# A change to a kernel

A Trainium2 kernel in Tile. Each change is traced through the code before it is run; then its result is given, and at the end why.

## The inputs

From the reference program:

~~~python
D_MODEL = 1024
BATCH = 1
SEQ = 1024
DEPTH = 1
HEAD_DIM = 64
MIX_WIDTH = D_MODEL
A_HEADS = (MIX_WIDTH // 2) // HEAD_DIM
A_KV_HEADS = 2
A_GROUP = A_HEADS // A_KV_HEADS
B_HEADS = (MIX_WIDTH // 2) // HEAD_DIM
WINDOW = 128
BLOCK = 128
D_FF = 4 * D_MODEL
EPS = 1e-6
A_Q_W = A_HEADS * HEAD_DIM
A_KV_W = A_KV_HEADS * HEAD_DIM
B_W = B_HEADS * HEAD_DIM
IN_SPLITS = tuple(np.cumsum([A_Q_W, A_KV_W, A_KV_W, B_W, B_W, B_W]).tolist())
IN_WIDTH = A_Q_W + 2 * A_KV_W + 3 * B_W + B_HEADS
kernel_name = "hybrid_swa_sinks_fox_sqrelu"
_drawn_inputs = setup_inputs
def setup_inputs(seed: int = 0) -> dict:
    key = jax.random.key(seed)
    ks = jax.random.split(key, 14)
    f32 = jnp.float32
    x = jax.random.normal(ks[0], (BATCH, SEQ, D_MODEL), f32)
    attn_norm_g = 1.0 + 0.02 * jax.random.normal(ks[1], (D_MODEL,), f32)
    w_in = jax.random.normal(ks[2], (D_MODEL, IN_WIDTH), f32) * D_MODEL ** -0.5
    b_forget = 2.0 + 0.5 * jax.random.normal(ks[3], (B_HEADS,), f32)
    q_norm_a = 1.0 + 0.02 * jax.random.normal(ks[4], (HEAD_DIM,), f32)
    k_norm_a = 1.0 + 0.02 * jax.random.normal(ks[5], (HEAD_DIM,), f32)
    sink_logits = 0.5 * jax.random.normal(ks[6], (A_HEADS,), f32)
    q_norm_b = 1.0 + 0.02 * jax.random.normal(ks[7], (HEAD_DIM,), f32)
    k_norm_b = 1.0 + 0.02 * jax.random.normal(ks[8], (HEAD_DIM,), f32)
    w_out = jax.random.normal(ks[9], (MIX_WIDTH, D_MODEL), f32) * MIX_WIDTH ** -0.5
    mlp_norm_g = 1.0 + 0.02 * jax.random.normal(ks[10], (D_MODEL,), f32)
    w_up = jax.random.normal(ks[11], (D_MODEL, D_FF), f32) * D_MODEL ** -0.5
    w_down = jax.random.normal(ks[12], (D_FF, D_MODEL), f32) * D_FF ** -0.5
    return {"x": x, "attn_norm_g": attn_norm_g, "w_in": w_in, "b_forget": b_forget,
            "q_norm_a": q_norm_a, "k_norm_a": k_norm_a, "sink_logits": sink_logits,
            "q_norm_b": q_norm_b, "k_norm_b": k_norm_b, "w_out": w_out,
            "mlp_norm_g": mlp_norm_g, "w_up": w_up, "w_down": w_down}
def setup_inputs(seed=0):
    import zlib
    import numpy as np
    out = dict(_drawn_inputs(seed))
    spreads = {}
    factors = {'attn_norm_g': 4.898,
     'q_norm_a': 8.0,
     'k_norm_a': 8.0,
     'q_norm_b': 8.0,
     'k_norm_b': 8.0,
     'mlp_norm_g': 8.97,
     'sink_logits': 8.0}
    for name, (base, spread) in spreads.items():
        noise = np.random.default_rng([zlib.crc32(name.encode()), seed]).standard_normal(out[name].shape)
        drawn = base * np.exp(spread * noise) if base else spread * noise
        out[name] = __import__('jax').numpy.asarray(drawn.astype(out[name].dtype))
    for name, factor in factors.items():
        out[name] = (out[name] * factor).astype(out[name].dtype)
    return out
~~~

## The kernel

This version passes the check below.

~~~python
import math
from contextlib import ExitStack, nullcontext
import concourse.bass as bass
import concourse.tile as tile
from concourse import mybir
from concourse._compat import with_exitstack
F32 = mybir.dt.float32
F32R = mybir.dt.float32r
BF16 = mybir.dt.bfloat16
AF = mybir.ActivationFunctionType
ALU = mybir.AluOpType
AX = mybir.AxisListType
PSUM = bass.MemoryType.PSUM
P = 128
D = 1024
S = 1024
KT = D // P
NT = S // P
HD = 64
NH = 8
FF = 4096
NF = FF // P
NJ = NF // 2
EPS = 1e-6
WN = 392
NW = 7
NWARM = 8
HPO = 8000
HPA = 5000
NU = 4
NS = 4
DEPTH = 2
ORDER_B = (0, 2, 1, 3)
ORDER_END = (1, 3, 0, 2)
PACE = (
    0, 0, 0, 0, 0, 0, 8, 10,
    9, 10, 11, 12, 13, 14, 15, 16,
    19, 20, 21, 22, 23, 24, 25, 26,
    27, 28, 29, 30, 31, 32, 33, 34,
    36, 38, 39, 41, 42, 43, 45, 46,
)
BIG = 1e30
@with_exitstack
def hybrid_layer(
    ctx: ExitStack,
    tc: tile.TileContext,
    xT: bass.AP,
    x: bass.AP,
    vecs: bass.AP,
    w_a0: bass.AP,
    w_a1: bass.AP,
    w_b: bass.AP,
    w_o: bass.AP,
    w_u: bass.AP,
    w_d: bass.AP,
    yT: bass.AP,
):
    nc = tc.nc
    def mm(out, lhsT, rhs, start, stop):
        return nc.tensor.matmul(out, lhsT, rhs, start=start, stop=stop)
    def split(hi, lo, src, hi_eng, lo_eng):
        if hi_eng is nc.scalar:
            hi_eng.copy(hi, src)
        else:
            hi_eng.tensor_copy(hi, src)
        lo_eng.tensor_tensor(out=lo, in0=src, in1=hi.bitcast(F32), op=ALU.subtract)
    def rsqrt(pool, out, t, shape, tag):
        r0 = pool.tile(shape, F32, tag=tag + "r0", name="r0")
        u = pool.tile(shape, F32, tag=tag + "u", name="u")
        nc.scalar.activation(r0, t, AF.Ln)
        nc.scalar.activation(r0, r0, AF.Exp, scale=-0.5)
        nc.vector.tensor_tensor(out=u, in0=r0, in1=r0, op=ALU.mult)
        nc.vector.tensor_tensor(out=u, in0=u, in1=t, op=ALU.mult)
        nc.vector.tensor_scalar(
            out=u, in0=u, scalar1=-0.5, scalar2=1.5, op0=ALU.mult, op1=ALU.add
        )
        nc.vector.tensor_tensor(out=out, in0=r0, in1=u, op=ALU.mult)
    cp = ctx.enter_context(tc.tile_pool(name="cp", bufs=1))
    ident = cp.tile([P, P], F32, name="ident")
    nc.gpsimd.memset(ident, 0.0)
    nc.gpsimd.affine_select(
        out=ident, in_=ident, pattern=[[-1, P]], compare_op=ALU.not_equal,
        fill=1.0, base=0, channel_multiplier=1,
    )
    ident_b = cp.tile([P, P], BF16, name="ident_b")
    nc.vector.tensor_copy(ident_b, ident)
    ones1 = cp.tile([P, 1], F32, name="ones1")
    nc.vector.memset(ones1, 1.0)
    vt = cp.tile([P, 36], F32, name="vt")
    nc.scalar.dma_start(vt, vecs)
    nc.scalar.preload_act_table_set("natural_log_exp_and_others")
    ga, gm, vec, bfb, snk = (
        vt[:, a:b] for a, b in ((0, 8), (8, 16), (16, 20), (20, 28), (28, 36))
    )
    nsnk = cp.tile([P, NH], F32, name="nsnk")
    nc.vector.tensor_scalar_mul(nsnk, snk, -1.0)
    gqk = cp.tile([P, 2], F32, name="gqk")
    for i in range(2):
        nc.vector.tensor_tensor(
            out=gqk[:, i : i + 1], in0=vec[:, 2 * i : 2 * i + 1],
            in1=vec[:, 2 * i + 1 : 2 * i + 2], op=ALU.mult,
        )
    nc.vector.tensor_scalar_mul(gqk, gqk, -0.25 / math.sqrt(HD))
    rstd = cp.tile([P, NT], F32, name="rstd")
    ep2 = cp.tile([P, NT], F32, name="ep2")
    rqk = cp.tile([P, NT, 6], F32, name="rqk")
    mix_d = tc.dram_tile([KT, P, S], F32, name="mix_d")
    part_d = tc.dram_tile([KT, P, S], F32, name="part_d")
    h_d = tc.dram_tile([KT, P, S], F32, name="h_d")
    hid_d = tc.dram_tile([7, NJ, P, 512], F32, name="hid_d")
    c_d = tc.dram_tile([NH, S], F32, name="c_d")
    rd_d = tc.dram_tile([2 * NH, S], F32, name="rd_d")
    nm_a, dn_a = (cp.tile([P, NH, NT], F32, name=name) for name in ("nm_a", "dn_a"))
    dn_b = [cp.tile([P, 2, NT], F32, name=f"dn_b{i}") for i in range(2)]
    st_in = ExitStack()
    xg_p = st_in.enter_context(tc.tile_pool(name="xg_p", bufs=1, side="left"))
    xh = xg_p.tile([P, KT, S], F32R, name="xh")
    xl = xg_p.tile([P, KT, S], F32R, name="xl")
    wp = st_in.enter_context(tc.tile_pool(name="wp", bufs=1, side="left"))
    at = ExitStack()
    ap1 = at.enter_context(tc.tile_pool(name="ap1", bufs=1, side="right"))
    ap2 = at.enter_context(tc.tile_pool(name="ap2", bufs=1, side="right"))
    maskd = ap2.tile([P, P], F32, tag="mt", name="maskd", bufs=2)
    nc.gpsimd.memset(maskd, 0.0)
    nc.gpsimd.affine_select(
        out=maskd, in_=maskd, pattern=[[-1, P]], compare_op=ALU.is_ge,
        fill=BIG, base=0, channel_multiplier=1,
    )
    mask_b = cp.tile([P, P], BF16, name="mask_b")
    nc.vector.tensor_copy(mask_b, maskd)
    qk_t = lambda name: ap1.tile([P, NT, 384], F32, tag="qk", name=name, bufs=2)
    def w_tiles():
        return [
            wp.tile([P, WN], dt, tag=tag, name=tag, bufs=n)
            for tag, dt, n in (("wr", F32, 3), ("wh", F32R, 8), ("wl", F32R, 8))
        ]
    st0 = ExitStack()
    ps0 = st0.enter_context(tc.tile_pool(name="ps0", bufs=1, space=PSUM))
    qps = [ps0.tile([P, 512], F32, name=f"qps{t}") for t in range(NT)]
    warm = ap2.tile([P, 512], BF16, tag="u", name="warm", bufs=NU)
    nc.vector.memset(warm, 0.0)
    for _ in range(NWARM):
        mm(qps[7], warm[:, :P], warm, True, True)
    halves = [slice(c * 512, (c + 1) * 512) for c in range(2)]
    for k in range(KT):
        xr = ap2.tile([P, S], F32, tag="s", name="xr", bufs=NS)
        wr, wh, wl = w_tiles()
        nc.sync.dma_start(xr[:, halves[0]], xT[k * P : (k + 1) * P, halves[0]])
        nc.sync.dma_start(wr[:, :384], w_a0[:, k, :])
        nc.sync.dma_start(xr[:, halves[1]], xT[k * P : (k + 1) * P, halves[1]])
        split(wh[:, :384], wl[:, :384], wr[:, :384], nc.vector, nc.gpsimd if k else nc.vector)
        for cs in halves:
            nc.scalar.activation(xh[:, k, cs], xr[:, cs], AF.Copy, scale=ga[:, k : k + 1])
            nc.vector.scalar_tensor_tensor(
                out=xl[:, k, cs], in0=xr[:, cs], scalar=ga[:, k : k + 1],
                in1=xh[:, k, cs].bitcast(F32), op0=ALU.mult, op1=ALU.subtract,
            )
        passes = ((xh, wh), (xh, wl), (xl, wh))
        order = (
            [(t, j) for j in range(3) for t in range(NT)] if k == 0
            else [(t, j) for t in range(NT) for j in range(3)]
        )
        for t, j in order:
            x_, w_ = passes[j]
            mm(
                qps[t][:, :384], x_[:, k, t * P : (t + 1) * P], w_[:, :384],
                k == 0 and j == 0, k == KT - 1 and j == 2,
            )
    q0 = qk_t("q0")
    for t in range(NT):
        eng = (nc.vector.tensor_copy, nc.scalar.copy)[t % 2]
        eng(q0[:, t, :], qps[t][:, :384])
    st0.close()
    psa = ExitStack()
    pa = psa.enter_context(tc.tile_pool(name="pa", bufs=1, space=PSUM, reuse_waits="tile"))
    psd = ExitStack()
    pd = psd.enter_context(tc.tile_pool(name="pd", bufs=2, space=PSUM, reuse_waits="tile"))
    def load_w(src, n):
        his, los = [], []
        for k in range(KT):
            wr, wh, wl = w_tiles()
            nc.sync.dma_start(wr[:, :n], src[:, k, :])
            with tc.high_priority(offset=HPO):
                split(wh[:, :n], wl[:, :n], wr[:, :n], nc.scalar, nc.gpsimd)
            his.append(wh)
            los.append(wl)
        return his, los
    def proj(w, n, t):
        his, los = w
        ps = pd.tile([P, 512], F32, tag="pd", name="ps")
        tsl = slice(t * P, (t + 1) * P)
        for k in range(KT):
            mm(ps[:, :n], xh[:, k, tsl], his[k][:, :n], k == 0, False)
            mm(ps[:, :n], xh[:, k, tsl], los[k][:, :n], False, False)
            mm(ps[:, :n], xl[:, k, tsl], his[k][:, :n], False, k == KT - 1)
        return ps
    def qknorm(x, nh, tlo, thi, r=None):
        n = thi - tlo
        w = nh * HD
        sq = ap2.tile([P, 1024], F32, tag="sq", name="sq", bufs=1)
        sqv = sq[:, : n * w].rearrange("p (t c) -> p t c", t=n)
        xv = x[:, tlo:thi, :w]
        nc.gpsimd.tensor_tensor(out=sqv, in0=xv, in1=xv, op=ALU.mult)
        ss, r0, u = (
            ap2.tile([P, 16], F32, tag=tag, name=tag, bufs=2)[:, : n * nh]
            for tag in ("ss", "sr0", "su")
        )
        nc.vector.tensor_reduce(
            out=ss, in_=sq[:, : n * w].rearrange("p (g d) -> p g d", d=HD),
            axis=AX.X, op=ALU.add,
        )
        th = lambda a: a.rearrange("p (t h) -> p t h", h=nh)
        nc.vector.scalar_tensor_tensor(
            out=th(ss), in0=th(ss), scalar=1.0 / HD,
            in1=ep2[:, tlo:thi].unsqueeze(2).to_broadcast([P, n, nh]),
            op0=ALU.mult, op1=ALU.add,
        )
        nc.scalar.activation(r0, ss, AF.Ln)
        nc.scalar.activation(r0, r0, AF.Exp, scale=-0.5)
        nc.vector.tensor_tensor(out=u, in0=r0, in1=r0, op=ALU.mult)
        nc.vector.tensor_tensor(out=u, in0=u, in1=ss, op=ALU.mult)
        na = nh + (2 if r is not None else 0)
        if r is None:
            rv = ap2.tile([P, 16], F32, tag="r", name="r", bufs=2)[:, : n * nh]
            rv = th(rv)
        else:
            rv = r[:, tlo:thi, :]
        nc.vector.scalar_tensor_tensor(
            out=rv[:, :, :nh], in0=th(u), scalar=3.0, in1=th(r0),
            op0=ALU.subtract, op1=ALU.mult,
        )
        for t in range(n):
            xt = x[:, tlo + t, : na * HD].rearrange("p (h d) -> p h d", d=HD)
            nc.gpsimd.tensor_tensor(
                out=xt, in0=xt, in1=rv[:, t].unsqueeze(2).to_broadcast([P, na, HD]), op=ALU.mult
            )
    def split_v(src, name):
        v = ap1.tile([P, NT, P], F32R, tag="v", name=name, bufs=2)
        nc.vector.tensor_copy(v[:, :, :HD], src)
        nc.gpsimd.tensor_tensor(
            out=v[:, :, HD:], in0=src, in1=v[:, :, :HD].bitcast(F32), op=ALU.subtract
        )
        return v
    def q_split(hi, lo, src, gain):
        nc.scalar.activation(hi, src, AF.Copy, scale=gain)
        nc.vector.scalar_tensor_tensor(
            out=lo, in0=src, scalar=gain, in1=hi.bitcast(F32), op0=ALU.mult, op1=ALU.subtract
        )
    def turn(x, col, w, c, name):
        pt = pa.tile([P, 512], F32, tag="tr", name=name, bufs=2)
        for j in range(4):
            nc.tensor.transpose(
                pt[:w, j * P : (j + 1) * P], x[:, 4 * c + j, col : col + w], ident
            )
        return pt
    qa = {}
    rows_of = [slice(h * HD, (h + 1) * HD) for h in range(2)]
    def tiles_q_a(g, c):
        for j in range(2):
            qa[g, j, c] = ap2.tile([P, 2, 512], F32R, tag="q1", name=f"q1a{g}{j}", bufs=4)
    def make_q_a(g, c, j):
        x, col = (((q0, 0), (q3, 0)), ((q3, P), (q3, 2 * P)))[g][j]
        q1 = qa[g, j, c]
        pt = turn(x, col, P, c, "ptq")
        for h in range(2):
            r, ro = rows_of[h], rows_of[1 - h]
            q_split(q1[r, h, :], q1[ro, h, :], pt[r, :], gqk[r, 0:1])
    def make_q_b(x, p):
        q1 = [ap2.tile([P, S], F32R, tag="q1", name=f"q1b{p}{h}", bufs=4) for h in range(2)]
        for c in range(2):
            cs = slice(c * 512, (c + 1) * 512)
            pt = turn(x, 0, P, c, "ptq")
            for h in range(2):
                r, ro = rows_of[h], rows_of[1 - h]
                q_split(q1[h][r, cs], q1[h][ro, cs], pt[r, :], gqk[r, 1:2])
        return q1
    k2_of = [ap2.tile([P, S], F32R, name=f"k2z{i}") for i in range(2)]
    def k_split(k1, i, src, cs, both):
        r, ro = rows_of[i], rows_of[1 - i]
        nc.scalar.copy(k1[r, cs], src)
        nc.scalar.copy(k1[ro, cs], src)
        for rr in (r, ro) if both else (r,):
            nc.vector.tensor_tensor(
                out=k2_of[i][rr, cs], in0=src, in1=k1[r, cs].bitcast(F32), op=ALU.subtract
            )
    def make_k_a(x, col):
        k1 = [ap2.tile([P, S], F32R, tag="k1", name=f"k1a{g}", bufs=2) for g in range(2)]
        for c in range(2):
            cs = slice(c * 512, (c + 1) * 512)
            pt = turn(x, col, P, c, "ptk")
            for g in range(2):
                k_split(k1[g], g, pt[rows_of[g], :], cs, True)
        return k1
    def make_k_b(x, col, p, h):
        k1 = ap2.tile([P, S], F32R, tag="k1", name=f"k1b{p}{h}", bufs=2)
        if p == 0:
            nc.gpsimd.memset(k2_of[h][rows_of[1 - h], :].bitcast(F32), 0.0)
        for c in range(2):
            cs = slice(c * 512, (c + 1) * 512)
            pt = turn(x, col + h * HD, HD, c, "ptk")
            k_split(k1, h, pt[:HD, :], cs, False)
        return k1
    def evict_pt(pt, cols):
        hi = ap2.tile([P, 512], F32R, tag="pth", name="pth", bufs=2)
        lo = ap2.tile([P, 512], F32R, tag="ptl", name="ptl", bufs=2)
        nc.scalar.copy(hi[:, cols], pt[:, cols])
        nc.vector.tensor_tensor(
            out=lo[:, cols], in0=pt[:, cols], in1=hi[:, cols].bitcast(F32), op=ALU.subtract
        )
        return hi, lo
    wa1 = load_w(w_a1, 392)
    rt = cp.tile([P, NT], F32, name="rt")
    for t in range(NT):
        xq = ap2.tile([P, S], F32, tag="s", name="xq", bufs=NS)
        nc.sync.dma_start(xq, x[t * P : (t + 1) * P, :])
        nc.scalar.activation(xq, xq, AF.Square, accum_out=rt[:, t : t + 1])
    nc.vector.tensor_scalar(
        out=rt, in0=rt, scalar1=1.0 / D, scalar2=EPS, op0=ALU.mult, op1=ALU.add
    )
    rsqrt(cp, rstd, rt, [P, NT], "rx")
    nc.vector.tensor_scalar_mul(ep2, rt, EPS)
    nc.vector.tensor_copy(rqk[:, :, 4:], rstd.unsqueeze(2).to_broadcast([P, NT, 2]))
    q3 = qk_t("q3")
    z = ap2.tile([P, NT, NH], F32, name="z")
    for t in range(NT):
        ps = proj(wa1, 392, t)
        nc.scalar.copy(q3[:, t, :], ps[:, :384])
        nc.vector.scalar_tensor_tensor(
            out=z[:, t, :], in0=ps[:, 384:392], scalar=rstd[:, t : t + 1], in1=bfb,
            op0=ALU.mult, op1=ALU.add,
        )
    for t in range(0, NT, 4):
        qknorm(q0, 4, t, t + 4, rqk)
    def forget_gates():
        zf = z.rearrange("p t h -> p (t h)")
        zt = ap2.tile([P, 4, NT * NH], F32, tag="sq", name="zt", bufs=1)
        ze, zs, zp = zt[:, 0], zt[:, 1], zt[:, 2]
        nc.vector.scalar_tensor_tensor(out=ze, in0=zf, scalar=-1.0, in1=zf, op0=ALU.mult, op1=ALU.min)
        nc.scalar.activation(ze, ze, AF.Exp)
        nc.vector.tensor_scalar(out=zs, in0=ze, scalar1=2.0, scalar2=None, op0=ALU.add)
        nc.vector.reciprocal(zs, zs)
        nc.vector.tensor_tensor(out=zs, in0=zs, in1=ze, op=ALU.mult)
        nc.vector.tensor_tensor(out=ze, in0=zs, in1=zs, op=ALU.mult)
        nc.vector.tensor_scalar_mul(zp, ze, 2.0 / 17.0)
        for n in (15, 13, 11, 9, 7, 5, 3):
            nc.vector.scalar_tensor_tensor(
                out=zp, in0=zp, scalar=2.0 / n, in1=ze, op0=ALU.add, op1=ALU.mult
            )
        nc.vector.scalar_tensor_tensor(out=zp, in0=zp, scalar=2.0, in1=zs, op0=ALU.add, op1=ALU.mult)
        lf = zt[:, 3].rearrange("p (t h) -> p t h", h=NH)
        nc.vector.scalar_tensor_tensor(
            out=lf.rearrange("p t h -> p (t h)"), in0=zf, scalar=0.0, in1=zp,
            op0=ALU.min, op1=ALU.subtract,
        )
        lft = ap2.tile([NH, S], F32, tag="s", name="lft", bufs=NS)
        cT = ap2.tile([NH, S], F32, tag="s", name="cT", bufs=NS)
        for c in range(2):
            pt = pa.tile([P, 512], F32, tag="tr", name="ptf", bufs=2)
            for j in range(4):
                nc.tensor.transpose(pt[:NH, j * P : (j + 1) * P], lf[:, 4 * c + j, :], ident)
            nc.vector.tensor_copy(lft[:, c * 512 : (c + 1) * 512], pt[:NH, :])
        onef = ap2.tile([NH, NT, P], F32, tag="bias", name="onef", bufs=2)
        nc.gpsimd.memset(onef, 1.0)
        nc.gpsimd.memset(onef[:, :, 0:1], 0.0)
        nc.vector.tensor_tensor_scan(
            out=cT, data0=onef.rearrange("h t q -> h (t q)"), data1=lft, initial=0.0,
            op0=ALU.mult, op1=ALU.add,
        )
        cv = cT.rearrange("h (t q) -> h t q", q=P)
        off = ap2.tile([NH, NT], F32, name="off")
        nc.vector.memset(off[:, 0:1], 0.0)
        for t in range(1, NT):
            nc.vector.tensor_tensor(
                out=off[:, t : t + 1], in0=off[:, t - 1 : t], in1=cv[:, t - 1, P - 1 : P],
                op=ALU.add,
            )
        nc.vector.tensor_tensor(
            out=cv, in0=cv, in1=off.unsqueeze(2).to_broadcast([NH, NT, P]), op=ALU.add
        )
        nc.sync.dma_start(c_d, cT)
    k1a = make_k_a(q0, P)
    for c in range(2):
        tiles_q_a(0, c)
    for c in range(2):
        make_q_a(0, c, 0)
    va = [split_v(q0[:, :, 256 + g * HD : 256 + (g + 1) * HD], f"va{g}") for g in range(2)]
    with tc.high_priority(offset=HPA):
        for t in range(0, NT, 2):
            qknorm(q3, 6, t, t + 2)
            if t % 4:
                make_q_a(0, t // 4, 1)
    forget_gates()
    ab = [ap2.tile([P, 4, 256], F32, tag="bias", name=f"ab{g}", bufs=2) for g in range(2)]
    dist = ap2.tile([P, 256], F32, tag="mt", name="dist", bufs=2)
    nc.gpsimd.iota(
        dist, pattern=[[-1, 256]], base=P, channel_multiplier=1,
        allow_small_or_imprecise_dtypes=True,
    )
    nc.gpsimd.affine_select(
        out=dist, in_=dist, pattern=[[-1, 256]], compare_op=ALU.is_ge, fill=BIG,
        base=P, channel_multiplier=1,
    )
    nc.gpsimd.affine_select(
        out=dist, in_=dist, pattern=[[1, 256]], compare_op=ALU.is_ge, fill=BIG,
        base=-1, channel_multiplier=-1,
    )
    for h in range(NH):
        nc.vector.tensor_scalar_mul(ab[h // 4][:, h % 4, :], dist, 2.0 ** -(h + 1))
    def scores_a(g, i):
        lo = 0 if i else P
        kr = slice(max(i - 1, 0) * P, max(i - 1, 0) * P + 256)
        pts = [
            ap2.tile([P, 2, 256], F32, tag=("u", "s")[j], name=f"sa{j}", bufs=(NU, NS)[j])
            for j in range(2)
        ]
        nm, dn = (a[:, 4 * g : 4 * g + 4, i] for a in (nm_a, dn_a))
        for h in range(2):
            sp = pa.tile([P, 2, 256], F32, tag="sc", name="sp", bufs=2)
            for j in range(2):
                qs = qa[g, j, i // 4][:, h, (i % 4) * P : (i % 4 + 1) * P]
                mm(sp[:, j, :], qs, k1a[g][:, kr], True, False)
                pe = mm(sp[:, j, :], qs, k2_of[g][:, kr], False, True)
            for j in range(2):
                hh = 2 * j + h
                n = 256 - lo
                nc.vector.tensor_tensor_reduce(
                    out=pts[j][:, h, lo:], in0=sp[:, j, :n], in1=ab[g][:, hh, lo:],
                    scale=1.0, scalar=nsnk[:, 4 * g + hh : 4 * g + hh + 1],
                    op0=ALU.add, op1=ALU.min, accum_out=nm[:, hh : hh + 1],
                )
        for hh in range(4):
            pr = pts[hh // 2][:, hh % 2, lo:]
            nc.scalar.activation(
                pr, pr, AF.Exp, scale=-1.0, bias=nm[:, hh : hh + 1],
                accum_out=dn[:, hh : hh + 1],
            )
        marks.append(pe.ins)
        return pts
    def mix_a(pts, g, i):
        pv = pa.tile([P, 512], F32, tag="pv", name="pv", bufs=2)
        kbs = ([i - 1] if i else []) + [i]
        for n, kb in enumerate(kbs):
            tp = pa.tile([P, 512], F32, tag="tr", name="tpa", bufs=2)
            c0 = (kb - i + 1) * P
            for hh in range(4):
                nc.tensor.transpose(
                    tp[:, hh * P : (hh + 1) * P], pts[hh // 2][:, hh % 2, c0 : c0 + P], ident
                )
            hi, lo_ = evict_pt(tp, slice(0, 512))
            mm(pv, va[g][:, kb, :], hi, n == 0, False)
            mm(pv, va[g][:, kb, :], lo_, False, n == len(kbs) - 1)
        tmp = ap2.tile([HD, 512], F32, tag="cmb", name="tmp", bufs=1)
        nc.scalar.copy(tmp, pv[HD:, :])
        mt = ap2.tile([P, 2, P], F32, tag="mt", name="mta", bufs=2)
        hv = lambda a: a.rearrange("p (j h q) -> p h j q", j=2, h=2)
        for h in range(2):
            nc.vector.tensor_tensor(
                out=mt[h * HD : (h + 1) * HD], in0=hv(pv[:HD, :])[:, h], in1=hv(tmp)[:, h],
                op=ALU.add,
            )
        for j in range(2):
            nc.sync.dma_start(mix_d[2 * g + j, :, i * P : (i + 1) * P], mt[:, j, :])
    def inverse_to(first, dn, n):
        pt = pa.tile([P, 512], F32, tag="tr", name="ptn", bufs=2)
        nc.tensor.transpose(pt[: n * NT, :P], dn.rearrange("p h t -> p (h t)"), ident)
        rd = ap2.tile([NH * NT, P], F32, tag="rdt", name="rd", bufs=1)
        nc.vector.reciprocal(rd[: n * NT], pt[: n * NT, :P])
        nc.sync.dma_start(
            rd_d[first : first + n].rearrange("h (t q) -> (h t) q", q=P), rd[: n * NT]
        )
    def inverse_a():
        es = ap2.tile([P, NH, NT], F32, name="es")
        nc.vector.tensor_tensor(
            out=es, in0=nm_a, in1=snk.unsqueeze(2).to_broadcast([P, NH, NT]), op=ALU.add
        )
        nc.scalar.activation(es, es, AF.Exp)
        nc.vector.tensor_tensor(out=dn_a, in0=dn_a, in1=es, op=ALU.add)
        inverse_to(0, dn_a, NH)
    marks = []
    def paced():
        return tc.issue_after(marks[-1]) if marks else nullcontext()
    def project_b(p):
        got = {}
        def tile_t(t):
            if t == 0:
                got["w"] = load_w(w_b[p], 384)
                qkb[p] = qk_t(f"qkb{p}")
            qk = qkb[p]
            with paced():
                ps = proj(got["w"], 384, t)
            with tc.high_priority(offset=HPO):
                nc.scalar.copy(qk[:, t, :], ps[:, :384])
            if t % 4 == 3:
                with tc.high_priority(offset=HPA):
                    qknorm(qk, 4, t - 3, t + 1, rqk)
        return [lambda t=t: tile_t(t) for t in range(NT)]
    heads = {}
    def prep_q(p):
        heads[p, "q"] = make_q_b(qkb[p], p)
    def prep_k(p, h):
        heads[p, "k1", h] = make_k_b(qkb[p], P, p, h)
        cb = ap2.tile([P, S], F32, tag="bias", name=f"cb{p}{h}", bufs=2)
        nc.sync.dma_start(cb, c_d[2 * p + h].partition_broadcast(P))
        heads[p, "cb", h] = cb
    def prep_v(p, h):
        c0 = 256 + h * HD
        heads[p, "v", h] = split_v(qkb[p][:, :, c0 : c0 + HD], f"vb{p}{h}")
    def scores_b(p, qp, h):
        q1, k1, k2, cb = heads[p, "q"][h], heads[p, "k1", h], k2_of[h], heads[p, "cb", h]
        probs = []
        for i in (2 * qp, 2 * qp + 1):
            nk = (i + 1) * P
            pr = ap2.tile(
                [P, S if i > 3 else 512], F32, tag="s" if i > 3 else "u", name="sb",
                bufs=NS if i > 3 else NU,
            )
            nm = ap2.tile([P, 4], F32, tag="nm", name="nmb", bufs=4)
            dn = ap2.tile([P, 4], F32, tag="dn", name="dnb", bufs=4)
            qs = q1[:, i * P : (i + 1) * P]
            for c in range((nk + 511) // 512):
                n = min(512, nk - c * 512)
                ne = max(n, 256)
                ks = slice(c * 512, c * 512 + ne)
                sp = pa.tile([P, 512], F32, tag="sc", name="spb", bufs=2)
                last = (c + 1) * 512 >= nk
                mm(sp[:, :ne], qs, k1[:, ks], True, False)
                mm(sp[:, :ne], qs, k2[:, ks], False, not last)
                if last:
                    pe = mm(sp[:, n - P : n], ident_b, mask_b, False, True)
                nc.vector.tensor_tensor_reduce(
                    out=pr[:, c * 512 : c * 512 + n], in0=sp[:, :n],
                    in1=cb[:, c * 512 : c * 512 + n], scale=1.0,
                    scalar=3e38 if c == 0 else nm[:, 0:1],
                    op0=ALU.add, op1=ALU.min, accum_out=nm[:, c : c + 1],
                )
            nc.scalar.activation(
                pr[:, :nk], pr[:, :nk], AF.Exp, scale=-1.0, bias=nm[:, c : c + 1],
                accum_out=dn_b[p % 2][:, h, i : i + 1] if p < 3 else dn[:, 0:1],
            )
            probs.append(pr)
            if p < 3:
                continue
            nc.vector.reciprocal(dn[:, 1:2], dn[:, 0:1])
            if i > 1:
                nc.vector.tensor_scalar_mul(pr[:, :nk], pr[:, :nk], dn[:, 1:2])
            else:
                nc.gpsimd.tensor_tensor(
                    out=pr[:, :nk], in0=pr[:, :nk],
                    in1=dn[:, 1:2].to_broadcast([P, nk]), op=ALU.mult,
                )
        marks.append(pe.ins)
        return probs
    def mix_b(probs, p, qp, h):
        r = slice(h * HD, (h + 1) * HD)
        pv = pa.tile([P, 512], F32, tag="pv", name="pvb", bufs=2)
        for b in range(qp + 1):
            tp = pa.tile([P, 512], F32, tag="tr", name="tpb", bufs=2)
            diag = b == qp
            for qi in range(2):
                for par in range(2):
                    if diag and qi == 0 and par == 1:
                        continue
                    kb = 2 * b + par
                    c0 = qi * 256 + (1 - par) * P
                    nc.tensor.transpose(
                        tp[:, c0 : c0 + P], probs[qi][:, kb * P : (kb + 1) * P], ident
                    )
            hi, lo = evict_pt(tp, slice(P if diag else 0, 512))
            if diag:
                nc.gpsimd.memset(hi[:, :P].bitcast(F32), 0.0)
                nc.gpsimd.memset(lo[:, :P].bitcast(F32), 0.0)
            hv = hi.rearrange("p (q k c) -> p q k c", q=2, k=2)
            lv = lo.rearrange("p (q k c) -> p q k c", q=2, k=2)
            pvo = pv[:, :256].rearrange("p (q c) -> p q c", q=2)
            for par in range(2):
                st = heads[p, "v", h][:, 2 * b + par, :]
                mm(pvo, st, hv[:, :, 1 - par, :], b == 0 and par == 0, False)
                mm(pvo, st, lv[:, :, 1 - par, :], False, diag and par == 1)
        tmp = ap2.tile([HD, 512], F32, tag="cmb", name="tmpb", bufs=1)
        nc.scalar.copy(tmp[:, :256], pv[HD:, :256])
        mt = ap2.tile([P, 256], F32, tag="mt", name="mtb", bufs=2)
        nc.vector.tensor_tensor(out=mt[r, :], in0=pv[:HD, :256], in1=tmp[:, :256], op=ALU.add)
        ms = slice(qp * 256, (qp + 1) * 256)
        if p < 3:
            nc.sync.dma_start(mix_d[4 + p, r, ms], mt[r, :])
        else:
            split(mh[7][r, ms], ml[7][r, ms], mt[r, :], nc.scalar, nc.vector)
    qkb = {}
    mh, ml = {}, {}
    pend = []
    def prep(f, *a):
        with tc.high_priority(offset=HPA):
            return f(*a)
    def drain(n):
        while len(pend) > n:
            prep(pend.pop(0))
    def unit(score, mix):
        got = prep(score)
        pend.append(lambda: mix(got))
        drain(DEPTH)
    fillers = []
    def fill(rest=False):
        while fillers and (rest or fillers[0][0] <= len(marks)):
            fillers.pop(0)[1]()
    def ahead(p, u):
        if p > 3:
            return
        if u == 4:
            prep(prep_q, p)
        if u == 5:
            prep(prep_k, p, 0)
        if u == 6:
            prep(prep_v, p, 0)
        if u == 7:
            prep(prep_k, p, 1)
    def heads_a(g):
        for i in range(NT):
            unit(lambda: scores_a(g, i), lambda got, i=i: mix_a(got, g, i))
            if g:
                ahead(0, i)
            if (g, i) in ((0, 4), (1, 0)):
                tiles_q_a(1, g)
                for j in range(2):
                    prep(make_q_a, 1, g, j)
            fill()
    def heads_b(p):
        for u in range(8):
            qp, h = (ORDER_END if p == 3 and u > 3 else ORDER_B)[u % 4], u // 4
            unit(lambda: scores_b(p, qp, h), lambda got, qp=qp, h=h: mix_b(got, p, qp, h))
            if u == DEPTH:
                prep(prep_v, p, 1)
                if p:
                    prep(inverse_to, 6 + 2 * p, dn_b[(p - 1) % 2], 2)
                else:
                    prep(inverse_a)
            ahead(p + 1, u)
            fill()
    pda = ExitStack()
    o = {}
    def slot(tag, name, shape, dt=F32, pool="zl"):
        return o[pool].tile([P] + shape, dt, tag=tag, name=name, bufs=1)
    def out_start():
        st_in.close()
        psd.close()
        o["zl"] = ctx.enter_context(
            tc.tile_pool(name="zl", bufs=1, side="left", reuse_waits="tile")
        )
        o["pm0"] = pda.enter_context(
            tc.tile_pool(name="pm0", bufs=1, space=PSUM, reuse_waits="tile")
        )
        mix_tiles(7)
        for e in range(4):
            load_mix(e)
    MIX = {7: "m0", 0: "m1", 1: "m2", 2: "m3", 3: "m4", 4: "m1", 5: "m2", 6: "m3"}
    def mix_tiles(e):
        m = slot(MIX[e], f"mix{e}", [2, S], F32R)
        mh[e], ml[e] = m[:, 0, :], m[:, 1, :]
    def load_mix(e):
        mix_tiles(e)
        m = slot(f"w{5 + e % 2}", "mix", [S])
        nc.sync.dma_start(ml[e].bitcast(F32), mix_d[e])
        for h in range(2):
            nc.sync.dma_start(m[rows_of[h], :], rd_d[2 * e + h].partition_broadcast(HD))
        nc.vector.tensor_tensor(out=m, in0=ml[e].bitcast(F32), in1=m, op=ALU.mult)
        split(mh[e], ml[e], m, nc.scalar, nc.gpsimd)
    nout = [0]
    def out_weights(dt, e0):
        i = nout[0] = nout[0] + 1
        wr = o["zl"].tile([P, 4, P], F32, tag="wor", name="wor", bufs=2)
        nc.sync.dma_start(wr, w_o[dt][:, e0 : e0 + 4, :])
        w = slot(f"w{i % 2}", "wos", [2, 4, P], F32R)
        split(w[:, 0], w[:, 1], wr, nc.scalar, nc.gpsimd)
        return w[:, 0], w[:, 1]
    def out_products(ps, w, es):
        wh, wl = w
        for e in es:
            j = e % 4
            for c in range(2):
                cs = slice(c * 512, (c + 1) * 512)
                mm(ps[c], wh[:, j, :], mh[e][:, cs], j == 0, False)
                mm(ps[c], wh[:, j, :], ml[e][:, cs], False, False)
            for c in range(2):
                cs = slice(c * 512, (c + 1) * 512)
                mm(ps[c], wl[:, j, :], mh[e][:, cs], False, j == 3)
    def first_banks():
        return [o["pm0"].tile([P, 512], F32, tag=f"m{c}", name=f"po{c}") for c in range(2)]
    def out_first(dt):
        xt = slot(f"w{2 + dt % 2}", "xt", [S])
        nc.sync.dma_start(xt, xT[dt * P : (dt + 1) * P, :])
        w = out_weights(dt, 0)
        ps = first_banks()
        with paced():
            out_products(ps, w, range(4))
        t = slot("w4", "pc", [S])
        for c in range(2):
            cs = slice(c * 512, (c + 1) * 512)
            nc.scalar.copy(t[:, cs], ps[c])
            nc.gpsimd.tensor_tensor(out=xt[:, cs], in0=xt[:, cs], in1=t[:, cs], op=ALU.add)
        nc.sync.dma_start(part_d[dt], xt)
    for p in range(4):
        fillers += [(PACE[8 * p + t], f) for t, f in enumerate(project_b(p))]
    fillers.append((0, out_start))
    fillers += [(PACE[32 + dt], lambda dt=dt: out_first(dt)) for dt in range(KT)]
    fillers += [(0, lambda: load_mix(4)), (0, lambda: load_mix(5))]
    fill()
    heads_a(0)
    heads_a(1)
    for p in range(4):
        heads_b(p)
    fill(True)
    load_mix(6)
    w = out_weights(0, 4)
    po_first = first_banks()
    with paced():
        out_products(po_first, w, range(4, 7))
    drain(0)
    out_products(po_first, w, [7])
    at.close()
    o["zr"] = ctx.enter_context(
        tc.tile_pool(name="zr", bufs=1, side="right", reuse_waits="tile")
    )
    UP = (1, 2, 3, 6, 7, 5, 4)
    bh, bl = {}, {}
    for i, n in enumerate(UP):
        bh[n] = slot(f"c{2 * i}", f"bh{n}", [4, 512], F32R, "zr")
        bl[n] = slot(f"c{2 * i + 1}", f"bl{n}", [4, 512], F32R, "zr")
    rr = o["zr"].tile([P, S], F32, name="rr")
    left, right = slice(0, 512), slice(512, 1024)
    part = {}
    def h_split(n, t, src, gain):
        hi, lo = bh[n][:, t, :], bl[n][:, t, :]
        nc.scalar.activation(hi, src, AF.Copy, scale=gain)
        nc.vector.scalar_tensor_tensor(
            out=lo, in0=src, scalar=gain, in1=hi.bitcast(F32), op0=ALU.mult, op1=ALU.subtract
        )
    def out_finish(dt, ps):
        t, gain = dt % 4, gm[:, dt : dt + 1]
        h = slot(f"w{2 + dt // 4}", "h", [S])
        nc.sync.dma_start(h, part_d[dt])
        for c, cs in enumerate((left, right)):
            nc.vector.tensor_tensor(out=h[:, cs], in0=ps[c], in1=h[:, cs], op=ALU.add)
        nc.sync.dma_start(h_d[dt], h)
        if dt < 4:
            h_split(1, t, h[:, left], gain)
            ts = part["t"] = slot("r1", "ts", [4, 512])
            b12 = part["b12"] = slot("w4", "b12", [512])
            nc.scalar.activation(b12, h[:, right], AF.Copy, scale=gain)
            nc.vector.scalar_tensor_tensor(
                out=ts[:, 0], in0=h[:, left], scalar=gain, in1=b12, op0=ALU.mult, op1=ALU.subtract
            )
            return
        ts, b12 = part["t"], part["b12"]
        h_split(2, t, h[:, left], gain)
        h_split(3, t, h[:, right], gain)
        for i, q, other, op in (
            (1, right, ts[:, 0], ALU.add),
            (2, right, b12, ALU.subtract),
            (3, left, ts[:, 1], ALU.subtract),
        ):
            nc.vector.scalar_tensor_tensor(
                out=ts[:, i], in0=h[:, q], scalar=gain, in1=other, op0=ALU.mult, op1=op
            )
        for i, n, eng in (
            (1, 6, nc.gpsimd), (2, 7, nc.vector), (0, 5, nc.gpsimd), (3, 4, nc.vector)
        ):
            split(bh[n][:, t], bl[n][:, t], ts[:, i], nc.scalar, eng)
    out_finish(0, po_first)
    pda.close()
    psa.close()
    pm = ctx.enter_context(tc.tile_pool(name="pm", bufs=1, space=PSUM, reuse_waits="tile"))
    bank = lambda name: pm.tile([P, 512], F32, tag="m", name=name, bufs=8)
    for dt in (4, 1, 5, 2, 6, 3, 7):
        w = out_weights(dt, 4)
        ps = [bank(f"po{c}") for c in range(2)]
        out_products(ps, w, range(4, 8))
        out_finish(dt, ps)
    def minus(out, a, b, eng=nc.vector):
        eng.tensor_tensor(out=out, in0=a, in1=b, op=ALU.subtract)
    def plus(out, a, b, eng=nc.vector):
        eng.tensor_tensor(out=out, in0=a, in1=b, op=ALU.add)
    nw = [4]
    def w_slot(name, shape, dt=F32):
        nw[0] = (nw[0] + 1) % NW
        return slot(f"w{nw[0]}", name, shape, dt)
    raws = {}
    def up_load(j):
        raws[j] = slot(f"r{j % 2}", "wur", [2, KT, P])
        for i in range(2):
            nc.sync.dma_start(raws[j][:, i], w_u[j + i * NJ])
    def up(j):
        if j + 1 < NJ:
            up_load(j + 1)
        raw = raws.pop(j)
        s = slot(("m4", "m0")[j % 2], "wus", [4, 4, P])
        a11, a12, a21, a22 = raw[:, 0, :4], raw[:, 0, 4:], raw[:, 1, :4], raw[:, 1, 4:]
        plus(s[:, 0], a21, a22)
        minus(s[:, 1], s[:, 0], a11)
        minus(s[:, 2], a11, a21)
        minus(s[:, 3], a12, s[:, 1])
        src = {1: a11, 2: a12, 3: s[:, 3], 4: a22, 5: s[:, 0], 6: s[:, 1], 7: s[:, 2]}
        m = {}
        for n in UP:
            w = w_slot("wu", [2, 4, P], F32R)
            split(w[:, 0], w[:, 1], src[n], nc.scalar, nc.vector if n in (2, 6, 5) else nc.gpsimd)
            m[n] = bank(f"pu{n}")
            for k in range(4):
                mm(m[n], w[:, 0, k], bh[n][:, k], k == 0, False)
                mm(m[n], w[:, 0, k], bl[n][:, k], False, False)
                mm(m[n], w[:, 1, k], bh[n][:, k], False, k == 3)
            if n == 1:
                u = slot("m1", "u", [4, 512])
                b = slot("m2", "hb", [4, 512])
                nc.scalar.copy(u[:, 0], m[1])
            if n == 2:
                plus(b[:, 0], m[2], u[:, 0])
            if n == 6:
                plus(u[:, 1], m[6], u[:, 0])
            if n == 7:
                plus(u[:, 2], m[7], u[:, 1])
            if n == 5:
                minus(u[:, 3], u[:, 1], m[5])
                minus(b[:, 2], u[:, 2], m[5])
                plus(b[:, 3], m[3], u[:, 3])
            if n == 4:
                plus(b[:, 1], m[4], u[:, 2])
        return lambda: up_end(j, b)
    def up_end(j, b):
        nc.scalar.activation(b, b, AF.Relu)
        nc.scalar.activation(b, b, AF.Square)
        t = slot("m3", "ht", [4, 512])
        b11, b21, b22, b12 = (b[:, i] for i in range(4))
        minus(t[:, 0], b11, b12)
        plus(t[:, 1], b22, t[:, 0])
        minus(t[:, 2], b22, b12)
        minus(t[:, 3], b21, t[:, 1])
        nc.sync.dma_start(hid_d[0:3, j].rearrange("n p c -> p n c"), b[:, :3])
        nc.sync.dma_start(hid_d[3:7, j].rearrange("n p c -> p n c"), t)
    HID = {1: 0, 2: 1, 3: 2, 5: 3, 6: 4, 7: 5, 4: 6}
    tmp = lambda name, n: o["zr"].tile([P, n], F32, tag="tmp", name=name, bufs=1)
    def square_of(dt):
        for cs in (left, right):
            t = rr[:, cs] if dt == 0 else tmp("sq", 512)
            nc.sync.dma_start(t, h_d[dt][:, cs])
            nc.scalar.activation(t, t, AF.Square)
            if dt:
                plus(rr[:, cs], rr[:, cs], t)
    def mean_square():
        ones = tmp("ones", P)
        nc.vector.memset(ones, 1.0)
        for c in range(2):
            cs = slice(c * 512, (c + 1) * 512)
            pr = bank("pms")
            mm(pr, ones, rr[:, cs], True, True)
            nc.vector.tensor_scalar(
                out=rr[:, cs], in0=pr, scalar1=1.0 / D, scalar2=EPS, op0=ALU.mult, op1=ALU.add
            )
            nc.vector.reciprocal(rr[:, cs], rr[:, cs])
    G = 4
    NG = NJ // G
    PHASES = (
        ((1, 7), ("a11", "a21")),
        ((6, 3), ("a22", "a21", "a11", "a12")),
        ((4, 5), ("a22", "a21")),
        ((2,), ("a12",)),
    )
    STEPS = [(f, g) for f in range(len(PHASES)) for g in range(NG)]
    SETS = (("r0", "m4"), ("r1", "m0"), ("m1", "m2"))
    FIRST = (("r0", "m4"), ("c10", "c11"), ("r1", "m0"), ("c12", "c13"))
    NC = 10
    blocks, banks = {}, {}
    ncs, nset = [0], [0]
    def down_load(i):
        f, g = STEPS[i]
        for name in PHASES[f][1]:
            a = blocks[i, name] = slot(f"c{ncs[0] % NC}", "wd" + name, [G, 512], F32, "zr")
            ncs[0] += 1
            n, m = int(name[1]) - 1, int(name[2]) - 1
            r0 = (g * G + m * NJ) * P
            nc.sync.dma_start(
                a, w_d[r0 : r0 + G * P, n * 512 : (n + 1) * 512].rearrange("(j p) d -> p j d", p=P)
            )
    def down_set():
        i = nset[0]
        nset[0] += 1
        return [
            slot(tag, name, [2, 2, 512], F32R, "zr" if tag[0] == "c" else "zl")
            for tag, name in zip(FIRST[i] if i < len(FIRST) else SETS[i % 3], ("hx", "wx"))
        ]
    def down(i):
        f, g = STEPS[i]
        products, names = PHASES[f]
        a = {name: blocks.pop((i, name)) for name in names}
        if g == 0:
            for n in products:
                banks[n] = [bank(f"pd{d}") for d in range(4)]
        for ci in range(2):
            c = slice(2 * ci, 2 * ci + 2)
            q = {name: t[:, c] for name, t in a.items()}
            if f == 0:
                minus(q["a21"], q["a11"], q["a21"])
                src = {1: q["a11"], 7: q["a21"]}
            elif f == 1:
                plus(q["a22"], q["a21"], q["a22"])
                minus(q["a11"], q["a22"], q["a11"])
                minus(q["a12"], q["a12"], q["a11"])
                src = {6: q["a11"], 3: q["a12"]}
            elif f == 2:
                plus(q["a21"], q["a21"], q["a22"])
                src = {4: q["a22"], 5: q["a21"]}
            else:
                src = {2: q["a12"]}
            for n in products:
                ps = banks[n]
                raw = w_slot("hr", [2, 512])
                j0 = g * G + 2 * ci
                nc.sync.dma_start(raw, hid_d[HID[n], j0 : j0 + 2].rearrange("j p c -> p j c"))
                x, w = down_set()
                split(x[:, 0], x[:, 1], raw, nc.scalar, nc.vector)
                own = n != products[0] or len(products) == 1 and ci
                split(w[:, 0], w[:, 1], src[n], nc.scalar, nc.vector if own else nc.gpsimd)
                for d in range(4):
                    ds_ = slice(d * P, (d + 1) * P)
                    for k in range(2):
                        first, end = g + ci + k == 0, (g, ci, k) == (NG - 1, 1, 1)
                        mm(ps[d], w[:, 0, k, ds_], x[:, 0, k], first, False)
                        mm(ps[d], w[:, 0, k, ds_], x[:, 1, k], False, False)
                        mm(ps[d], w[:, 1, k, ds_], x[:, 0, k], False, end)
                if (g, ci) == (NG - 1, 1):
                    finish(n, ps)
    sums = {}
    def sum_of(name, i):
        t = sums[name] = slot(f"c{NC + i}", name, [4, 512], F32, "zr")
        return t
    def h_add(c, dt, cs):
        h = slot("m3", "hy", [4, 512])
        nc.sync.dma_start(h, h_d[dt : dt + 4, :, cs].rearrange("t p s -> p t s"))
        r = rr[:, cs].unsqueeze(1).to_broadcast([P, 2, 512])
        for d in (slice(0, 2), slice(2, 4)):
            nc.vector.tensor_tensor(out=c[:, d], in0=c[:, d], in1=r, op=ALU.mult)
            plus(c[:, d], c[:, d], h[:, d])
    def h_sum(c, dt, cs):
        h_add(c, dt, cs)
        nc.sync.dma_start(
            yT[dt * P : (dt + 4) * P, cs].rearrange("(t p) s -> p t s", p=P), c
        )
    def finish(n, ps):
        if n in (1, 7):
            t = sum_of(f"m{n}", n == 7)
        elif n == 6:
            t = sum_of("m16", 2)
        elif n == 4:
            t = sum_of("c21", 3)
        for d in range(4):
            if n in (1, 7):
                (nc.scalar.copy if n == 1 else nc.vector.tensor_copy)(t[:, d], ps[d])
            elif n == 6:
                plus(t[:, d], ps[d], sums["m1"][:, d])
            elif n == 3:
                m7 = sums["m7"][:, d]
                plus(m7, m7, sums["m16"][:, d])
                plus(sums["m16"][:, d], ps[d], sums["m16"][:, d])
            elif n == 4:
                plus(t[:, d], ps[d], sums["m7"][:, d])
            elif n == 5:
                for name in ("m16", "m7"):
                    minus(sums[name][:, d], sums[name][:, d], ps[d])
            else:
                y = sums["m1"][:, d]
                nc.vector.tensor_tensor(out=ps[d], in0=ps[d], in1=rr[:, left], op=ALU.mult)
                plus(y, ps[d], y)
                nc.sync.dma_start(yT[d * P : (d + 1) * P, left], y)
        if n == 5:
            h_sum(sums["c21"], 4, left)
            h_sum(sums["m7"], 4, right)
            h_sum(sums["m16"], 0, right)
            h_add(sums["m1"], 0, left)
    up_load(0)
    for j in range(NJ):
        end = up(j)
        if j < NJ - 1:
            end()
        if 1 <= j <= KT:
            square_of(j - 1)
        if j == KT + 1:
            mean_square()
    down_load(0)
    for i in range(len(STEPS)):
        if i + 1 < len(STEPS):
            down_load(i + 1)
        down(i)
        if i == 0:
            end()
_INS = ["xT", "x", "vecs", "w_a0", "w_a1", "w_b", "w_o", "w_u", "w_d"]
def _layout(x, attn_norm_g, w_in, b_forget, q_norm_a, k_norm_a, sink_logits,
            q_norm_b, k_norm_b, w_out, mlp_norm_g, w_up, w_down):
    import numpy as np
    c = np.ascontiguousarray
    rows = lambda w: w.reshape(KT, P, -1).transpose(1, 0, 2)
    cols = lambda g: np.asarray(g).reshape(KT, P).T
    two = lambda g: np.concatenate([g, g]).reshape(P, 1)
    rep = lambda g: np.broadcast_to(np.asarray(g).reshape(1, NH), (P, NH))
    w_in = np.asarray(w_in)
    qa = w_in[:, :512]
    qb, kb, vb = (w_in[:, 768 + 512 * i : 1280 + 512 * i] for i in range(3))
    pair = lambda w, p: w[:, p * P : (p + 1) * P]
    arrays = {
        "xT": np.asarray(x)[0].T,
        "x": np.asarray(x)[0],
        "vecs": np.concatenate(
            [cols(attn_norm_g), cols(mlp_norm_g), two(q_norm_a), two(k_norm_a),
             two(q_norm_b), two(k_norm_b), rep(b_forget), rep(sink_logits)], axis=1
        ),
        "w_a0": rows(np.concatenate([qa[:, :P], w_in[:, 512:768]], axis=1)),
        "w_a1": rows(np.concatenate([qa[:, P:], w_in[:, 2304:]], axis=1)),
        "w_b": np.stack([
            rows(np.concatenate([pair(qb, p), pair(kb, p), pair(vb, p)], axis=1))
            for p in range(4)
        ]),
        "w_o": np.asarray(w_out).reshape(KT, P, KT, P).transpose(2, 1, 0, 3),
        "w_u": np.asarray(w_up).reshape(KT, P, NF, P).transpose(2, 1, 0, 3),
        "w_d": np.asarray(w_down),
    }
    return {n: c(a) for n, a in arrays.items()}
def kernel(**inputs):
    import numpy as np
    import concourse.bacc as bacc
    from concourse.bass_utils import run_bass_kernel_spmd
    nc = bacc.Bacc(
        "TRN2", target_bir_lowering=False, num_devices=1, dynamic_dma_scratch_size=4096
    )
    laid = _layout(**inputs)
    arrays, args = {}, []
    for name in _INS:
        a = laid[name]
        arrays[f"in_{name}_dram"] = a
        args.append(
            nc.dram_tensor(f"in_{name}_dram", a.shape, mybir.dt.from_np(a.dtype), kind="ExternalInput").ap()
        )
    args.append(nc.dram_tensor("out_0_dram", (D, S), F32, kind="ExternalOutput").ap())
    with tile.TileContext(nc, schedule_with_timeline_sim=True) as tc:
        hybrid_layer(tc, *args)
    r = run_bass_kernel_spmd(nc, [arrays], core_ids=[0])
    y = np.asarray(r.results[0]["out_0_dram"])
    return np.ascontiguousarray(y.T).reshape(1, S, D)
~~~

## The check

Each version is built for the chip and then run in the instruction-level simulator with its race detector on. The run must end, and the outputs must be finite and agree with the reference within bounds. A version can fail by a data race, a semaphore race, a deadlock, NaN or inf, wrong values, a read of memory that it has not written, or a refusal by the build. The simulator fills memory that was never written with NaN and refuses most reads of bytes that still belong to an earlier tile. Tile gives a tile its slot at its first write; tiles of one tag take their slots in the order in which the code first writes them, while other ready work may be reordered; a deadlock over slots is found when the kernel is built.

## Change 1, to the kernel above

~~~diff
--- before.py
+++ after.py
@@ -105,6 +105,7 @@
     ep2 = cp.tile([P, NT], F32, name="ep2")
     rqk = cp.tile([P, NT, 6], F32, name="rqk")
     mix_d = tc.dram_tile([KT, P, S], F32, name="mix_d")
+    mixs_d = tc.dram_tile([KT - 1, 2, P, S], F32, name="mixs_d")
     part_d = tc.dram_tile([KT, P, S], F32, name="part_d")
     h_d = tc.dram_tile([KT, P, S], F32, name="h_d")
     hid_d = tc.dram_tile([7, NJ, P, 512], F32, name="hid_d")
@@ -476,6 +477,18 @@
         nc.scalar.activation(es, es, AF.Exp)
         nc.vector.tensor_tensor(out=dn_a, in0=dn_a, in1=es, op=ALU.add)
         inverse_to(0, dn_a, NH)
+    def split_mix(e):
+        m = ap2.tile([P, S], F32, name=f"mixr")
+        q = ap2.tile([P, S], F32, name="mixn")
+        hl = ap2.tile([P, 2, S], F32R, name="mixs")
+        nc.sync.dma_start(m, mix_d[e])
+        for h in range(2):
+            nc.sync.dma_start(q[rows_of[h], :], rd_d[2 * e + h].partition_broadcast(HD))
+        for c in range(2):
+            cs = slice(c * 512, (c + 1) * 512)
+            nc.vector.tensor_tensor(out=m[:, cs], in0=m[:, cs], in1=q[:, cs], op=ALU.mult)
+            split(hl[:, 0, cs], hl[:, 1, cs], m[:, cs], nc.scalar, nc.gpsimd)
+        nc.sync.dma_start(mixs_d[e].rearrange("c p s -> p c s"), hl.bitcast(F32))
     marks = []
     def paced():
         return tc.issue_after(marks[-1]) if marks else nullcontext()
@@ -586,7 +599,7 @@
         else:
             split(mh[7][r, ms], ml[7][r, ms], mt[r, :], nc.scalar, nc.vector)
     qkb = {}
-    mh, ml = {}, {}
+    mh, ml, mixt = {}, {}, {}
     pend = []
     def prep(f, *a):
         with tc.high_priority(offset=HPA):
@@ -633,6 +646,11 @@
                     prep(inverse_to, 6 + 2 * p, dn_b[(p - 1) % 2], 2)
                 else:
                     prep(inverse_a)
+            if u == 5:
+                if p:
+                    split_mix(3 + p)
+            if 0 < p < 3 and u in (1, 6):
+                split_mix(2 * p - 2 + (u == 6))
             ahead(p + 1, u)
             fill()
     pda = ExitStack()
@@ -653,16 +671,11 @@
             load_mix(e)
     MIX = {7: "m0", 0: "m1", 1: "m2", 2: "m3", 3: "m4", 4: "m1", 5: "m2", 6: "m3"}
     def mix_tiles(e):
-        m = slot(MIX[e], f"mix{e}", [2, S], F32R)
+        m = mixt[e] = slot(MIX[e], f"mix{e}", [2, S], F32R)
         mh[e], ml[e] = m[:, 0, :], m[:, 1, :]
     def load_mix(e):
         mix_tiles(e)
-        m = slot(f"w{5 + e % 2}", "mix", [S])
-        nc.sync.dma_start(ml[e].bitcast(F32), mix_d[e])
-        for h in range(2):
-            nc.sync.dma_start(m[rows_of[h], :], rd_d[2 * e + h].partition_broadcast(HD))
-        nc.vector.tensor_tensor(out=m, in0=ml[e].bitcast(F32), in1=m, op=ALU.mult)
-        split(mh[e], ml[e], m, nc.scalar, nc.gpsimd)
+        nc.sync.dma_start(mixt[e].bitcast(F32), mixs_d[e].rearrange("c p s -> p c s"))
     nout = [0]
     def out_weights(dt, e0):
         i = nout[0] = nout[0] + 1
@@ -791,7 +804,7 @@
         if j + 1 < NJ:
             up_load(j + 1)
         raw = raws.pop(j)
-        s = slot(("m4", "m0")[j % 2], "wus", [4, 4, P])
+        s = slot(("m0", "m4")[j % 2], "wus", [4, 4, P])
         a11, a12, a21, a22 = raw[:, 0, :4], raw[:, 0, 4:], raw[:, 1, :4], raw[:, 1, 4:]
         plus(s[:, 0], a21, a22)
         minus(s[:, 1], s[:, 0], a11)
@@ -864,8 +877,8 @@
         ((2,), ("a12",)),
     )
     STEPS = [(f, g) for f in range(len(PHASES)) for g in range(NG)]
-    SETS = (("r0", "m4"), ("r1", "m0"), ("m1", "m2"))
-    FIRST = (("r0", "m4"), ("c10", "c11"), ("r1", "m0"), ("c12", "c13"))
+    SETS = (("r0", "m0"), ("r1", "m4"), ("m1", "m2"))
+    FIRST = (("r0", "m0"), ("c10", "c11"), ("r1", "m4"), ("c12", "c13"))
     NC = 10
     blocks, banks = {}, {}
     ncs, nset = [0], [0]
@@ -1026,7 +1039,7 @@
     import concourse.bacc as bacc
     from concourse.bass_utils import run_bass_kernel_spmd
     nc = bacc.Bacc(
-        "TRN2", target_bir_lowering=False, num_devices=1, dynamic_dma_scratch_size=4096
+        "TRN2", target_bir_lowering=False, num_devices=1, dynamic_dma_scratch_size=2048
     )
     laid = _layout(**inputs)
     arrays, args = {}, []
~~~

### Trace

1. The diff, hunk by hunk.
   - `mixs_d` is a new DRAM tile, [7, 2, 128, 1024] fp32.
   - `split_mix(e)` adds three untagged `ap2` tiles: `m` [P, S], `q` [P, S] and `hl` [P, 2, S]. It reads `mix_d[e]` and `rd_d[2e..2e+1]`, and writes `mixs_d[e]`.
   - `mixt` is a new dictionary holding the whole tile behind `mh`/`ml`.
   - `heads_b` calls `split_mix(3 + p)` at u = 5 for p > 0, and `split_mix(2p-2)` and `split_mix(2p-1)` at u = 1 and u = 6 for p = 1, 2.
   - `load_mix` becomes one DMA from `mixs_d[e]`.
   - `wus` swaps m4 and m0 by parity. `SETS` and `FIRST` swap them too.
   - The DMA scratch falls from 4096 to 2048 bytes.

2. Is each `e` produced once? With p = 1, u = 1, 5, 6 give e = 0, 4, 1. With p = 2 they give e = 2, 5, 3. With p = 3, u = 5 gives e = 6. All seven slices of `mixs_d` have a writer, and index 6 is within `KT - 1` = 7.

3. Are the inputs of `split_mix` written earlier in the code?
   - `inverse_a` at p = 0, u = 2 writes `rd_d` rows 0-7, which serve e = 0..3.
   - `inverse_to(6 + 2 * p, ...)` at u = 2 writes rows 8-9, 10-11 and 12-13 for p = 1, 2, 3. Each comes before u = 5, which needs the same pair.
   - `mix_d[3 + p]` comes from the `mix_b` calls of pair p-1. `drain(DEPTH)` leaves two pending, so u = 1 of the next pair traces the last of them.
   - `mix_d[0..3]` are complete by p = 0, u = 1.

   The reads inside `split_mix` have their writers.

4. Are the operands legal? `nc.vector.tensor_tensor` takes two SBUF fp32 inputs that both start at partition 0. The `split` uses a scalar copy and a GpSimd subtract, all in SBUF, with no PSUM operand. `hl.bitcast(F32)` into an fp32 DRAM tile casts nothing, so the sync queue may carry it. The Trainium skill's DMA page says a later DMA reading an earlier one's bytes needs the completion semaphore. Tile supplies that wait when the write is traced first.

5. That condition makes the order of `load_mix` against `split_mix` matter. When does `out_start` run? It stands behind the 32 projections, the last of which has `PACE[31]` = 34. `heads_a` leaves 16 marks, and pair p at unit u has 16 + 8p + u + 1. The value 34 is reached at p = 2, u = 1. In that trip `split_mix(2)` runs first, then `fill()` pops projection 31 and `out_start` (pace 0). The latter loops `for e in range(4): load_mix(e)`.
   - e = 0 and e = 1 were written in p = 1, and e = 2 just now.
   - e = 3 is written by `split_mix(3)` at p = 2, u = 6, when marks = 39.

   So `load_mix(3)` is traced five units before its producer and gets no dependency on it. It would read bytes of `mixs_d[3]` that nobody has written. The later write only waits for that read.

6. The remaining loads: `load_mix(4)` and `load_mix(5)` stand behind the `out_first` fillers, whose last pace is 46. Marks reach 46 at p = 3, u = 5, after `split_mix(4)` and `split_mix(5)` in p = 1 and p = 2. `load_mix(6)` follows `fill(True)`, after p = 3. These three are ordered.

7. Does the space allow the kernel to build at all? The new tiles sit in `ap2` with tags of their own. They are needed at p = 1, while `st_in` is still open, since it closes only in `out_start`. The total is formed in bytes per partition.
   - `cp`: 512 + 256 + 32 + 160 + 4·32 + 192 + 256 + 256 + 128 + 256 + 3·32 = 2272.
   - `xg_p`: 2·32768 = 65536.
   - `wp`: 19·1568 = 29792.
   - `ap1`: qk 2·12288 + v 2·4096 = 32768.
   - `ap2`, large tags: mt 2048, u 8192, s 16384, sq 4096, q1 16384, k2z 8192, k1 8192, pth and ptl 8192, bias 8192, cmb 2048. Together 81920.
   - `ap2`, small tags: ss/sr0/su 384, r 128, z 256, off 32, rdt 512, es 256, nm and dn 256. Together 1824, so `ap2` was 83744.

   Before the change: 2272 + 65536 + 29792 + 32768 + 83744 = 214112. With 4096 of scratch that is 218208, under 224 KiB = 229376.

8. After the change `ap2` grows by 4096 + 4096 + 8192 = 16384, to 100128. The five pools total 230496. That passes the 229376 active bytes given by the Trainium skill's SBUF page by 1120, before any scratch. With 2048 of scratch the limit is 227328 and the excess is 3168. The scratch cut frees only 2048.

9. Could sharing lower that total? The seven calls of `split_mix` already share one slot per name. None of the three tiles carries `tag="s"`, `"q1"` or another existing tag, so none reuses a slot. `xg_p` and `wp` are open from before the projections until `out_start`. `ap1` and `ap2` stay open until `at.close()`, so no pool in the sum is closed when `mixr` is first needed. The excess stands unless the builder trims pools in a way the printed lines do not show.

10. The m0/m4 swap: `mix7` holds m0 until the last `out_products`. `up(0)` now takes m0 and `up(1)` takes m4. Both are single-slot tags of 8192 bytes, and each later tile is written after the former's last reader in code order. `FIRST` and `SETS` pair r0 with m0 and r1 with m4 over the same shapes. With NJ = 16, `up(15)` uses m4, and the first down set takes m0, last used by `up(14)`. No cycle appears.

11. Weighing: two faults stand. The pool total exceeds SBUF by about 3 KiB, which is met while allocating at build time, before anything runs. Behind it, `load_mix(3)` reads unwritten `mixs_d[3]` on every schedule, which would surface as an unwritten read or as NaN. The forecast is a build refusal for lack of space. Should the allocator somehow fit the pools, the unwritten read would fail the run instead.

Verdict before the run: the build refuses it (chance of passing: 2 in 100).

### Result

The version was refused by the build.

~~~text
ValueError: Not enough space for pool "ap2" with 97.78125 kb per partition, max_allocated=0 in MemoryType.SB. There was 94.53125 kb per partition left
  Pool allocated at kernel.py:123
  line 1054, in kernel: hybrid_layer(tc, *args)
~~~

## Trying a fix

Steps 7 to 9 found the message's fault: pool "ap2" wants 97.78125 kb, the 100128 bytes of step 8, and 94.53125 kb, 96800 bytes, was left, so 3328 bytes must go. Step 5 found the one behind it: `load_mix(3)` is traced before `split_mix(3)`. Both are mended.

~~~diff
--- before.py
+++ after.py
@@ -480,12 +480,12 @@
     def split_mix(e):
         m = ap2.tile([P, S], F32, name=f"mixr")
-        q = ap2.tile([P, S], F32, name="mixn")
         hl = ap2.tile([P, 2, S], F32R, name="mixs")
-        nc.sync.dma_start(m, mix_d[e])
+        raw = hl[:, 1, :].bitcast(F32)
+        nc.sync.dma_start(raw, mix_d[e])
         for h in range(2):
-            nc.sync.dma_start(q[rows_of[h], :], rd_d[2 * e + h].partition_broadcast(HD))
+            nc.sync.dma_start(m[rows_of[h], :], rd_d[2 * e + h].partition_broadcast(HD))
         for c in range(2):
             cs = slice(c * 512, (c + 1) * 512)
-            nc.vector.tensor_tensor(out=m[:, cs], in0=m[:, cs], in1=q[:, cs], op=ALU.mult)
+            nc.vector.tensor_tensor(out=m[:, cs], in0=raw[:, cs], in1=m[:, cs], op=ALU.mult)
             split(hl[:, 0, cs], hl[:, 1, cs], m[:, cs], nc.scalar, nc.gpsimd)
         nc.sync.dma_start(mixs_d[e].rearrange("c p s -> p c s"), hl.bitcast(F32))
@@ -650,6 +650,7 @@
                 if p:
                     split_mix(3 + p)
-            if 0 < p < 3 and u in (1, 6):
-                split_mix(2 * p - 2 + (u == 6))
+            early = {(1, 1): 0, (1, 3): 1, (1, 6): 2, (2, 1): 3}
+            if (p, u) in early:
+                split_mix(early[p, u])
             ahead(p + 1, u)
             fill()
~~~

Loading the raw mix into the low half of `hl` and the reciprocals into `m` removes `mixn`, 4096 bytes: `ap2` needs 96032 of 96800. Each low chunk is overwritten only after its product is in `m`, as the old `load_mix` did. `split_mix(3)` now precedes `fill()` at p = 2, u = 1, so all seven loads follow their writers. The remaining risks are the 2048-byte scratch and a later pool; `zl` takes 90112 of the 95328 bytes freed. Chance of passing: 85 in 100.

The patched version passed the check.

The patched version passed, so `ap2` and the pools opened later fit with 2048 of scratch. It was not run on a chip. The patch cures the overflow. No run had the old order of `load_mix(3)` with enough space, so that hunk is not proven alone. The next raw load now waits for the store of `hl`. By the code, tagging `m` as `"s"` would save the same 4096 bytes; that was not run.

## Why change 1 failed

The rule is that all pools open at once, with the DMA scratch, must fit in one SBUF partition; it comes from the refusal and the Trainium skill's SBUF page. Before the change these lines were safe because `load_mix` scaled the mix in `ml[e]` and `slot(f"w{5 + e % 2}", "mix", [S])`. Both lie in `zl`, opened after `st_in.close()`, so they cost `ap2` nothing.

On a chip. The build refuses this version, so no program exists and nothing reaches a chip.

The trace in hindsight. Steps 7 and 8 decided it. Step 8's "the excess is 3168" is false: the true excess is 3328, because 160 bytes beyond the listed pools and scratch are taken somewhere that the printed lines do not show. Step 9's doubt, whether the builder trims pools, is settled: it did not. Step 5's second fault stands by the code but was never run with enough space.

To carry over. When a change adds tags, slots or larger tiles to a pool, sum in bytes every pool that is open at the same time, together with the scratch. When work moves from a consumer to an earlier producer, count the trip at which each consumer is traced against the trip that writes its index.
